# A change to a kernel

A Trainium2 kernel in raw Bass. Each change is traced through the code before it is run; then its result is given, and at the end why.

## The inputs

From the reference program:

~~~python
D_MODEL = 1024
BATCH = 1
SEQ = 256
DEPTH = 2
GRID_W = 64
CTX_LEN = 256
N_EVEN = (DEPTH + 1) // 2
N_ODD = DEPTH // 2
EPS = 1e-6
A_CH = D_MODEL // 2
CONV_K = 31
B_CH = D_MODEL // 2
B_HEADS = 8
B_HD = B_CH // B_HEADS
CHUNK = 128
IN_E = 2 * A_CH + 2 * B_CH
QK_NOPE = 128
QK_ROPE = 64
V_HD = 128
MLA_HEADS = D_MODEL // V_HD
Q_RANK = 384
KV_RANK = 256
IN_O = Q_RANK + KV_RANK + QK_ROPE
ROPE_AXIS = QK_ROPE // 2
ROPE_FREQS = ROPE_AXIS // 2
ROPE_BASE = 10000.0
Q_BLOCK = 128
ATTN_SCALE = (QK_NOPE + QK_ROPE) ** -0.5
D_FF = 2816
N_EXPERTS = 8
TOP_K = 2
D_EXPERT = 3584
DEPTH_2 = 1
HEAD_DIM = 64
ATTN_SCALE_2 = HEAD_DIM ** -0.5
SWA_HEADS = 8
SWA_KV_HEADS = 2
SWA_WINDOW = 128
SWA_Q = SWA_HEADS * HEAD_DIM
SWA_KV = SWA_KV_HEADS * HEAD_DIM
SSM_WIDTH = 512
SSM_GROUP = 16
SSM_GROUPS = SSM_WIDTH // SSM_GROUP
SSM_STATE = 64
DT_MIN = 0.001
DT_MAX = 0.1
MOBA_HEADS = 8
MOBA_KV_HEADS = 2
MOBA_BLOCK = 256
MOBA_TOPK = 3
MOBA_Q_CHUNK = 64
MOBA_Q = MOBA_HEADS * HEAD_DIM
def setup_inputs(seed=0):
    out = dict(first_inputs(seed))
    for name, value in second_inputs(seed + 1).items():
        if name != "x":
            out[name + "_2"] = value
    return out
def setup_inputs(seed=0):
    import zlib
    import numpy as np
    out = dict(_drawn_inputs(seed))
    spreads = {}
    factors = {'e_conv_b': 8.0,
     'e_ln_a_g': 7.093,
     'e_ln_a_b': 7.167,
     'e_ln_v_g': 8.0,
     'e_ln_v_b': 8.0,
     'e_b_s': 8.0,
     'o_g_q': 8.0,
     'o_g_kv': 8.0,
     'norm_mix_2': 5.911,
     'sinks_2': 77.425,
     'lam_re_2': 64.0,
     'lam_im_2': 37.52,
     'log_step_2': 39.384,
     'b_re_2': 52.28,
     'b_im_2': 53.024,
     'c_re_2': 52.872,
     'c_im_2': 51.68,
     'norm_ffn_2': 8.721,
     'norm_final_2': 22.541}
    for name, (base, spread) in spreads.items():
        noise = np.random.default_rng([zlib.crc32(name.encode()), seed]).standard_normal(out[name].shape)
        drawn = base * np.exp(spread * noise) if base else spread * noise
        out[name] = __import__('jax').numpy.asarray(drawn.astype(out[name].dtype))
    for name, factor in factors.items():
        out[name] = (out[name] * factor).astype(out[name].dtype)
    return out
~~~

## The kernel

This version passes the check below. Parts that the changes do not touch are left out, as marked.

~~~python
from contextlib import ExitStack
from dataclasses import dataclass
import numpy as np
import concourse.bass as bass
from concourse import mybir
F32 = mybir.dt.float32
F32R = mybir.dt.float32r
I32 = mybir.dt.int32
ALU = mybir.AluOpType
ACT = mybir.ActivationFunctionType
AX = mybir.AxisListType.X
P = 128
D = 1024
T = 256
KT = D // P
DEPTH = 2
EPS = 1e-6
CONV_K = 31
PAD = CONV_K // 2
B_HEADS = 8
MLA_HEADS = 8
NOPE, ROPE, V_HD = 128, 64, 128
Q_RANK, KV_RANK = 384, 256
MLA_SCALE = (NOPE + ROPE) ** -0.5
D_FF = 2816
FT = D_FF // P
N_EXPERTS = 8
D_EXPERT = 3584
ET = D_EXPERT // P
SPARE = 5
N_ITEMS = N_EXPERTS + SPARE
# ... lines 32 to 38 stand in the diff
SWA_WINDOW = 128
SSM_TILES = 16
UNITS = 2 * MLA_HEADS
S_BANKS = (0, 1, 2, 7)
def mla_unit(u):
    return 2 * (u // 4) + u % 2, P * (u // 2 % 2)
SSM_L = 128
FF2 = 4096
SLOPES = 2.0 ** (-8.0 * np.arange(1, N_HEADS2 + 1) / N_HEADS2)
RING = 3
SLOT = 4096
N_ADA = 24
CH_OUT0 = N_ADA
CH_UP, CH_DOWN, CH_KV, CH_Q, CH_UKV, CH_UQ, CH_WO = 26, 37, 43, 44, 45, 46, 48
N_FIRST = 50
TWO_PARTS = range(CH_UP, CH_DOWN)
UP_WIDE = 1024
UP_BLOCKS = -(-D_EXPERT // UP_WIDE)
HALVES, UP_HALVES = 42, 28
PLACES = 12
def up_half(m):
    block, r = divmod(m, 8)
    if block < UP_BLOCKS - 1:
        return block, r // 4, [2 * (r % 4), 2 * (r % 4) + 1]
    return block, r // 2, [4 * (r % 2) + k for k in range(4)]
def block_halves(block):
    return 8 if block < UP_BLOCKS - 1 else 4
def sub_block(block):
    return 512 if block < UP_BLOCKS - 1 else 256
def block_of_tile(i):
    return min(i // 8, UP_BLOCKS - 1)
LARGE, MIDDLE, LOW, SMALL = (64, 64, 32), (64, 32), (64,), (32,)
@dataclass(frozen=True)
class Group:
    first: int
    members: tuple
    up1: tuple
    up3: tuple
    turn: tuple
    down: tuple
    scatter: tuple
    gathered: tuple
    turn_after: tuple
    put_parts: int
    def parts(self):
        out, at = [], 0
        for j, widths in enumerate(self.members):
            for i, w in enumerate(widths):
                out.append((j, w, 64 * i, at))
                at += w
        return out
    def of_member(self, j):
        return [p for p, part in enumerate(self.parts()) if part[0] == j]
    def cap(self):
        return sum(sum(m) for m in self.members)
    def per_bank(self):
        fit = 512 // self.cap()
        return next(n for n in (8, 4, 3, 2) if n <= fit)
    def order(self):
        out = []
        for block in range(UP_BLOCKS):
            for j in range(len(self.members)):
                out += [(j, 8 * block + m) for m in range(block_halves(block))]
        return out + [(j, m) for j in range(len(self.members)) for m in range(UP_HALVES, HALVES)]
    def at(self, j, m):
        return self.order().index((j, m))
    def small_parts(self):
        return [p for p, part in enumerate(self.parts()) if part[1] == 32]
    def up_done(self, j, block, mat):
        return self.at(j, 8 * block + block_halves(block) // 2 * (mat + 1) - 1)
    def event(self, block, p):
        return block * len(self.parts()) + p
    def cross(self, block, p):
        small = self.small_parts()
        return block * len(small) + small.index(p)
    def turn_at(self, block, p):
        return self.up_done(self.parts()[p][0], block, 1) + self.turn_after[p]
    def turn_before(self, block, p):
        own = self.event(block, p)
        users = [self.event(b, q) for b in range(block + 1) for q in range(len(self.parts())) if self.turn[q] == self.turn[p]]
        return max((u for u in users if u < own), default=None)
    def downs(self):
        return self.at(0, UP_HALVES)
def one(first, widths, up1, up3, turn, down, gathered=(0, 1), put_parts=None):
# ... lines 123 to 132 stand in the diff
FLUSH_AT, ADD_AT, PUT_AT, PUT_SB_AT, SELECT_AT, GATHER_AFTER = 1, 3, 4, 5, 12, 5
def before(count, n=len(GROUPS)):
    return sum(count(g) for g in GROUPS[:n])
def events_of(g):
    return UP_BLOCKS * len(g.parts())
def crosses_of(g):
    return UP_BLOCKS * len(g.small_parts())
def halves_of(g):
    return HALVES * len(g.members)
STATIC_HALVES = before(halves_of)
LOOP_PLACES = [(STATIC_HALVES + j) % PLACES for j in range(7)]
STATIC_USES = [len(range(p, STATIC_HALVES, PLACES)) for p in range(PLACES)]
ADA_BANKS = (4, 5)
LNA_BANK = 6
ADA_FIRST = 4
ADA_PART = 4
COL_GROUPS = 4
Z_GROUPS = 16
def taps_after(m):
    first, last = (max(0, 2 * CONV_K * (n - 3) // (Z_GROUPS - 5)) for n in (m, m + 1))
    return range(first, last)
def ada_after(m):
    first, last = (ADA_FIRST + max(0, (N_ADA - ADA_FIRST) * (n - 2) // (Z_GROUPS - 2)) for n in (m, m + 1))
    return range(first, last)
def z_group(m):
    return (m // 2, m % 2) if m < 8 else (m % 4, m // 4)
C2_A, C2_B, C2_QA, C2_QM, C2_GATE, C2_SWA, C2_MOBA, C2_GLU, C2_SSM, C2_OUT, C2_FF1, C2_FF2 = (
    0, 1, 2, 3, 4, 10, 11, 12, 13, 14, 16, 24)
N_SECOND = 32
def parts(n):
    return 2 if n in TWO_PARTS else 1
def landed(n):
    return 16 * sum(parts(m) for m in range(n % RING, n + 1, RING))
def landed2(n):
    return 16 * sum(parts(m) for m in range(n % RING, N_FIRST, RING)) + 16 * (n // RING + 1)
QUARTER, SPLIT = SLOT // 4, 4
HALF = SLOT // 2
FU_PAIR = 4
FU_UP = FU_PAIR * FT
FU_DOWN = FT
FFN_FIRST = 2
def pair_used(p):
    return FU_PAIR * (p + 1) + SPLIT
def half_used(half):
    return FU_UP + FU_DOWN * (half + 1) + SPLIT
F2_CHUNKS = FF2 // 512
F2_UP = 4 * F2_CHUNKS
F2_PAIRS = FF2 // 256
F2_FIRST = 2
REGION = 28288
def columns(sizes):
    at, out = 0, {}
    for name, n in sizes:
        out[name] = (at, at + n)
        at += n
    return out, at
CONST_COLS, N_CONST = columns([("ident", P), ("tri", P), ("iota", P), ("iota8", 8), ("swa_dist", 384),
                               ("moba_dist", 384), ("rot", ROPE), ("cos", T), ("sin", T)])
PARAM_COLS, N_PARAM = columns([("c", 16), ("norm_g", 32), ("b_ada", 96), ("final_g", 8), ("norm_mix", 8),
                               ("norm_ffn", 8), ("norm_final", 8), ("conv_b", 4), ("ln_a_g", 4),
                               ("ln_a_b", 4), ("d_skip", 4), ("g_q", 3), ("g_kv", 2), ("conv_w", 4 * CONV_K),
                               ("lam_re", 16), ("lam_im", 16), ("log_step", 16), ("sinks", 8),
                               ("router", KT * N_EXPERTS)])
FAR = 1e33
NORMS = [(KT, 2, True), (KT, 2, True), (KT, 2, True), (2, 2, False), (3, 1, False), (KT, 1, True),
         (KT, 2, False), (KT, 1, False), (KT, 1, False)]
(N_MIX0, N_FFN0, N_MIX1, N_KV, N_Q, N_MOE, N_MIX2, N_FFN2, N_END2) = range(9)
NORM_BANK = {N_FFN0: 0}
FOLDED = {N_FFN0: (4, 1), N_MIX1: (4, 2), N_MOE: (KT - 1, 3), N_FFN2: (KT - 1, 4)}
def tiles_before(n):
    return sum(kt for kt, _, _ in NORMS[:n])
def modulated_before(n):
    return sum(kt for kt, _, mod in NORMS[:n] if mod)
X_MIX0, X_FFN0, X_MIX1, X_MOE, X_MIX2, X_FFN2 = (KT * i for i in range(1, 7))
PROJ = ([(C2_A, "dup", 0, ("ka", 0)), (C2_A, "dup", 64, ("ka", 1)), (C2_A, "tok", 128, ("va", 0)),
         (C2_A, "feat", 256, ("u", 0)), (C2_A, "feat", 384, ("u", 1)),
         (C2_B, "feat", 0, ("u", 2)), (C2_B, "feat", 128, ("u", 3)),
         (C2_B, "feat", 256, ("qm", 0)), (C2_B, "feat", 384, ("qm", 1))]
        + [(C2_QA, "feat", 128 * i, ("qa", i)) for i in range(4)]
        + [(C2_QM, "feat", 128 * i, ("qm", 2 + i)) for i in range(2)]
# ... lines 213 to 219 left out
def build(nc, A, out):
    with ExitStack() as ctx:
# ... lines 222 to 339 left out
        s_ht_ready = sem("ht_ready")
        s_he_ready = sem("he_ready")
# ... lines 342 to 384 left out
        psum = ctx.enter_context(nc.psum_tensor("psum", [P, 8, 512], F32))
# ... lines 386 to 705 left out
        def _(pe):
# ... lines 707 to 981 left out
            def gather(g, grp):
# ... lines 983 to 985 left out
                for k in range(KT):
                    b, at = grp.gathered[k // per], cap * (k % per)
# ... lines 988 to 1006 left out
            def turn(grp, block, p, ev):
                j, w, _, _ = grp.parts()[p]
                own, previous = grp.event(block, p), grp.turn_before(block, p)
                pe.wait_ge(s_eh_ready, ev + own + 1)
                if previous is not None:
                    pe.wait_ge(s_he_ready, ev + previous + 1)
                width = sub_block(block)
                inner = e_h[:, p, 0:width].rearrange("p (k s two) -> p k two s", s=P, two=2)
                for c in range(width // P):
                    eh = inner[:, c // 2, c % 2, :]
                    if w == 64:
                        mm = pe.transpose(psum[:, grp.turn[p], P * c:P * c + P], eh, ident)
                    elif c == 0:
                        mm = pe.matmul(psum[:, grp.turn[p], 0:64], eh[0:64, :], ident[0:64, 0:64], start=True, stop=True)
                    else:
                        mm = pe.transpose(psum[:, grp.turn[p], 64 * c:64 * c + 64], eh[0:64, :], ident[0:64, 0:64])
                mm.then_inc(s_ht_ready, 1)
            def experts(g, grp, ev, cr, hv, arrived, previous, following):
                parts = grp.parts()
                n = len(parts)
                pe.wait_ge(s_xg_ready, g + 1)
                for at, (j, m) in enumerate(grp.order()):
                    own = grp.of_member(j)
                    p, count = arrived(at)
                    pe.wait_ge(place_in[p], count)
                    place = half_place(p)
                    if m < UP_HALVES:
                        block, mat, ks = up_half(m)
                        width = sub_block(block)
                        w = place.rearrange("p (k n) -> p k n", k=len(ks))
                        if ks[0] == 0:
                            larges = [q for q in own if parts[q][1] == 64]
                            smalls = [q for q in own if parts[q][1] == 32]
                            if mat == 0:
                                if block and larges:
                                    pe.wait_ge(s_up_silu, ev + grp.event(block - 1, larges[-1]) + 1)
                                if smalls and grp.cross(block, smalls[0]):
                                    pe.wait_ge(s_up_cross, cr + grp.cross(block, smalls[0]))
                            else:
                                if grp.event(block, own[0]):
                                    pe.wait_ge(s_eh_ready, ev + grp.event(block, own[0]))
                                if block == 0 and j == 0 and previous:
                                    pe.wait_ge(s_y_added, 4 * g)
                        for q in own:
                            _, pw, _, slot0 = parts[q]
                            to = (grp.up3 if mat else grp.up1)[q]
                            for i, k in enumerate(ks):
                                for b in range(2):
                                    moving = w[:, i, width * b:width * b + width]
                                    if pw == 64:
                                        for tg in range(2):
                                            r = 64 * b + 32 * tg
                                            mm = pe.matmul(psum[r:r + 32, to, 0:width], x_full[:, k, slot0 + 32 * tg:slot0 + 32 * tg + 32],
                                                           moving, start=(k == 0), stop=(k == KT - 1))
                                    else:
                                        r = 32 * b + 64 * (k % 2)
                                        mm = pe.matmul(psum[r:r + 32, to, 0:width], x_full[:, k, slot0:slot0 + 32],
                                                       moving, start=(k < 2), stop=(k >= KT - 2))
                    else:
                        i0 = 2 * (m - UP_HALVES)
                        if i0 == 0:
                            banks = {grp.down[q] for q in own}
                            if banks & set(grp.up1):
                                pe.wait_ge(s_up_silu, ev + grp.event(UP_BLOCKS - 1, n - 1) + 1)
                            if banks & set(grp.up3):
                                pe.wait_ge(s_eh_ready, ev + grp.event(UP_BLOCKS - 1, n - 1) + 1)
                        if i0 % 8 == 0:
                            pe.wait_ge(s_he_ready, ev + grp.event(block_of_tile(i0), own[-1]) + 1)
                        for q in own:
                            _, pw, _, slot0 = parts[q]
                            for two in range(2):
                                i = i0 + two
                                for half in range(2):
                                    moving = place[:, D * two + 512 * half:D * two + 512 * half + 512]
                                    if pw == 64:
                                        for tg in range(2):
                                            r = 64 * half + 32 * tg
                                            mm = pe.matmul(psum[r:r + 32, grp.down[q], :], he[:, i, slot0 + 32 * tg:slot0 + 32 * tg + 32],
                                                           moving, start=(i == 0), stop=(i == ET - 1))
                                    else:
                                        r = 64 * half + 32 * two
                                        mm = pe.matmul(psum[r:r + 32, grp.down[q], :], he[:, i, slot0:slot0 + 32],
                                                       moving, start=(i < 2), stop=(i >= ET - 2))
                    mm.then_inc(s_half_used, 1)
                    if at == FLUSH_AT and previous:
                        scatter(g, previous, grp.scatter)
                    if at == PUT_AT:
                        if not previous:
                            pe.wait_ge(s_put_first, 1)
                        turn_put(grp.put_parts)
                    for block in range(UP_BLOCKS):
                        for q in range(n):
                            if at == grp.turn_at(block, q):
                                if block == 0 and q == 0:
                                    pe.wait_ge(s_put_sb, g + 1)
# ... lines 1102 to 1107 stand in the diff
            gather(0, GROUPS[0])
            for g, grp in enumerate(GROUPS):
                n0 = before(halves_of, g)
                experts(g, grp, before(events_of, g), before(crosses_of, g), n0,
                        lambda at: ((n0 + at) % PLACES, 16 * ((n0 + at) // PLACES + 1)),
                        GROUPS[g - 1].put_parts if g else 0, (GROUPS + (LAST,))[g + 1])
            pe.wait_ge(s_items_ready, 2)
            n_loop = pe.value_load(item_list[0:1, N_ITEMS:N_ITEMS + 1], min_val=1, max_val=1 + SPARE)
            with pe.Fori(0, n_loop) as i:
                experts(i + len(GROUPS), LAST, i * events_of(LAST) + before(events_of), i * crosses_of(LAST) + before(crosses_of),
                        i * HALVES + STATIC_HALVES,
                        lambda m: (LOOP_PLACES[m % 7], i * (16 * HALVES // 7) + 16 * (STATIC_USES[LOOP_PLACES[m % 7]] + m // 7 + 1)),
                        LAST.put_parts, LAST)
            scatter(n_loop + len(GROUPS), LAST.put_parts, LAST.scatter)
            norm(N_MIX2, sq_both, TAIL)
            def project(t):
                n, kind, c, _ = PROJ[t]
                if t in (ci[0] for ci in CHUNK_ITEMS):
                    pe.wait_ge(w_in[n % RING], landed2(n))
                if t == 1:
                    pe.wait_ge(s_norm_std, N_MIX2 + 1)
                if t >= 2:
                    pe.wait_ge(s_proj_sb, t - 1)
                w, b = slot(n), bank(6 + t % 2)
                if kind == "feat":
                    mm = group(b[:, 0:T], [(w[:, k, c:c + P], H[:, 0, k, :]) for k in range(KT)])
                elif kind == "dup":
                    for k in range(KT):
                        if t == 0:
                            pe.wait_ge(s_h_ready, tiles_before(N_MIX2) + k + 1)
                        for half in range(2):
                            mm = pe.matmul(b[64 * half:64 * half + 64, 0:T], w[:, k, c:c + HEAD], H[:, 0, k, :],
                                           start=(k == 0), stop=(k == KT - 1))
                else:
                    for i in range(2):
                        mm = group(b[:, i * P:(i + 1) * P], [(H[:, 0, k, i * P:(i + 1) * P], w[:, k, c:c + P]) for k in range(KT)])
                mm.then_inc(s_proj_ready, 1)
            def state_input(r):
                j = r // 2
                pe.wait_ge(s_proj_sb, U_ITEM[j] + 1)
                if r:
                    pe.wait_ge(s_xs_used, r)
                for v in range(2):
                    for i in range(2):
                        mm = pe.matmul(psum[:, 4 + v, i * T:(i + 1) * T], bb_T[:, v, 2 * r + i, :], u_T[:, j, :],
                                       start=True, stop=True)
                mm.then_inc(s_xs_ready, 1)
            def state_output(j):
                pe.wait_ge(s_hs_ready, 4 * (j + 1))
                pe.wait_ge(s_diag_ready, 1)
                if j:
                    pe.wait_ge(s_y_sb, j)
                pe.wait_ge(s_ao_sb, 2 * j + 1)
                pairs = [(c_wide[:, v, 4 * j + i, :], ssm_h[:, v, i, :]) for i in range(4) for v in range(2)]
                group(bank(3)[:, T:2 * T], pairs + [(diag_d[:, j, :], u_T[:, j, :])]).then_inc(s_y_psum, 1)
            def head_parts(a):
                q, k, v = (qa, ka, va) if a < 8 else (qm, km, vm)
                lo = 64 * (a % 2)
                return q[:, (a % 8) // 2, :], k, v, slice(lo, lo + 64), (a % 8) // 4
            def scores(a):
                q, k, _, rows, g = head_parts(a)
                if a >= 2:
                    pe.wait_ge(s_am_ready, a - 1)
                pe.matmul(bank(a % 2)[:, 0:P], q[rows, 0:P], k[rows, g, 0:P], start=True, stop=True)
                pe.matmul(bank(a % 2)[:, P:P + T], q[rows, P:T], k[rows, g, :], start=True, stop=True).then_inc(s_as_ready, 1)
            def turn2(a):
                pe.wait_ge(s_ap_ready, a + 1)
                if a:
                    pe.wait_ge(s_apt_sb, a)
                for i in range(3):
                    mm = pe.transpose(psum[:, 2, i * P:(i + 1) * P], p2[:, a % 2, i * P:(i + 1) * P], ident)
                mm.then_inc(s_apt_ready, 1)
            def values(a):
                _, _, v, rows, g = head_parts(a)
                pe.wait_ge(s_apt_sb, a + 1)
                if a >= 2 and a % 2 == 0:
                    pe.wait_ge(s_ao_sb, a // 2)
                    pe.wait_ge(s_y_sb, (a // 2 + 1) // 2)
                w = [v[:, i, g * HEAD:(g + 1) * HEAD] for i in range(2)]
                pt = [pT2[:, a % 2, i * P:(i + 1) * P] for i in range(3)]
# ... lines 1188 to 1300 left out
        def _(act):
# ... lines 1302 to 1501 left out
            def tokens(g, grp):
                act.wait_ge(s_gather_ready, g + 1)
                cap, per = grp.cap(), grp.per_bank()
                for b in range(-(-KT // per)):
                    k0, k1 = per * b, min(per * b + per, KT)
                    a = act.activation(x_full[:, k0:k1, 0:cap], bank(grp.gathered[b])[:, 0:cap * (k1 - k0)].rearrange("p (k s) -> p k s", s=cap),
                                       ACT.Copy)
                a.then_inc(s_xg_ready, 1)
            def inner_turned(grp, block, p, ev):
                _, w, _, slot0 = grp.parts()[p]
                c, b = sub_block(block) // P, 2
                act.wait_ge(s_ht_ready, ev + grp.event(block, p) + 1)
                tiles = slice(8 * block, 8 * block + b * c)
                act.activation(he[:, tiles, slot0:slot0 + w].rearrange("p (b c) w -> p c b w", b=b),
                               bank(grp.turn[p])[:, 0:b * c * w].rearrange("p (c b w) -> p c b w", c=c, b=b),
                               ACT.Copy).then_inc(s_he_ready, 1)
# ... lines 1518 to 1523 left out
            def experts(g, grp, ev, cr, hv, previous, following):
                parts = grp.parts()
                for at, (j, m) in enumerate(grp.order()):
                    if at == FLUSH_AT and previous:
                        flush_even(previous, hv)
                    for block in range(UP_BLOCKS):
                        for q in range(len(parts)):
# ... lines 1531 to 1534 left out
                            if block:
                                act.wait_ge(s_ht_ready, ev + grp.event(block - 1, q) + 1)
# ... lines 1537 to 1548 left out
                    for block in range(UP_BLOCKS):
                        for q in range(len(parts)):
                            if at == grp.turn_at(block, q):
                                inner_turned(grp, block, q, ev)
                    if at == grp.downs() + GATHER_AFTER:
                        tokens(g + 1, following)
            act.wait_ge(s_items_ready, 1)
            tokens(0, GROUPS[0])
            for g, grp in enumerate(GROUPS):
                experts(g, grp, before(events_of, g), before(crosses_of, g), before(halves_of, g),
# ... lines 1559 to 1561 left out
            with act.Fori(0, n_loop) as i:
                experts(i + len(GROUPS), LAST, i * events_of(LAST) + before(events_of), i * crosses_of(LAST) + before(crosses_of),
# ... lines 1564 to 1675 left out
        def _(dve):
# ... lines 1677 to 1728 left out
            for t, place in enumerate(SLOT_PLACE):
# ... lines 1730 to 2007 left out
            for t in range(2):
                for part, width in enumerate(MIDDLE):
# ... lines 2010 to 2104 left out
            def experts(g, grp, ev, cr, hv, previous, following, following_first):
                parts = grp.parts()
                for at, (j, m) in enumerate(grp.order()):
# ... lines 2108 to 2111 left out
                    for block in range(UP_BLOCKS):
                        width = sub_block(block)
                        for q in range(len(parts)):
                            done = grp.up_done(parts[q][0], block, 0)
                            if at == done + 1 and parts[q][1] == 32:
                                dve.wait_ge(s_half_used, hv + done + 1)
                                s = grp.cross(block, q)
                                if s:
                                    last = (block, grp.small_parts()[-2]) if q == grp.small_parts()[-1] and len(grp.small_parts()) > 1 else (
                                        block - 1, grp.small_parts()[-1])
                                    dve.wait_ge(s_up_silu, ev + grp.event(*last) + 1)
                                both_rows(0, grp.up1[q], width).then_inc(s_up_cross, 1)
                    for block in range(UP_BLOCKS):
                        width = sub_block(block)
                        for q in range(len(parts)):
                            done = grp.up_done(parts[q][0], block, 1)
                            if at == done + 1:
# ... lines 2129 to 2135 left out
                                dve.wait_ge(s_up_silu, ev + grp.event(block, q) + 1)
                                dve.tensor_tensor(e_h[rows, q, 0:width], e_h[rows, q, 0:width], other, ALU.mult).then_inc(s_eh_ready, 1)
                    if at == SELECT_AT:
                        dve.wait_ge(s_put_turned, g + 1)
                        select(following, following_first)
            dve.wait_ge(s_y_zero, 1)
            for g, grp in enumerate(GROUPS):
                following = (GROUPS + (LAST,))[g + 1]
                experts(g, grp, before(events_of, g), before(crosses_of, g), before(halves_of, g),
                        GROUPS[g - 1] if g else None, following, following.first)
            dve.wait_ge(s_items_ready, 2)
            n_loop = dve.value_load(item_list[0:1, N_ITEMS:N_ITEMS + 1], min_val=1, max_val=1 + SPARE)
            with dve.Fori(0, n_loop) as i:
                experts(i + len(GROUPS), LAST, i * events_of(LAST) + before(events_of), i * crosses_of(LAST) + before(crosses_of),
# ... lines 2150 to 2460 left out
~~~

## The check

Each version is built for the chip and then run in the instruction-level simulator with its race detector on. The run must end, and the outputs must be finite and agree with the reference within bounds. A version can fail by a data race, a semaphore race, a deadlock, NaN or inf, wrong values, a read of memory that it has not written, or a refusal by the build. The simulator fills memory that was never written with NaN and refuses most reads of bytes that still belong to an earlier tile.

## Change 1, to the kernel above

~~~diff
--- before.py
+++ after.py
@@ -32,7 +32,7 @@
 PLACE_CAPS = (96, 160, 96, 96, 96, 64, 32, 32)
 SPARE_CAP = 96
 LEVELS = 2
-SLOT_PLACE = (0, 6, 1, 7, 2, 3, 5, 4)
+SLOT_PLACE = (0, 2, 6, 1, 7, 3, 5, 4)
 HEAD = 64
 SCALE2 = HEAD ** -0.5
 N_HEADS2 = 16
@@ -123,10 +123,9 @@
     return Group(first, (widths,), up1, up3, turn, down, (2, 3, 4, 5), gathered, (2, 2, 3)[:len(widths)],
                  put_parts or len(widths))
 GROUPS = (one(0, MIDDLE, (0, 1), (2, 3), (4, 5), (6, 7)),
-          one(1, SMALL, (0,), (2,), (4,), (7,)),
-          Group(2, (LARGE, SMALL), (0, 1, 6, 6), (2, 3, 7, 7), (4, 5, 4, 5), (0, 1, 6, 7), (2, 3, 4, 5), (0, 1, 2, 3), (3, 3, 6, 2), 4),
-          Group(4, (MIDDLE,), (2, 3), (0, 1), (4, 5), (6, 7), (0, 1, 4, 5), (2, 3), (2, 2), 2),
-          one(5, MIDDLE, (0, 1), (2, 3), (4, 5), (6, 7)),
+          Group(1, (MIDDLE, SMALL), (0, 1, 1), (2, 3, 3), (4, 5, 4), (7, 2, 3), (2, 3, 4, 5), (0, 1), (2, 3, 2), 3),
+          Group(3, (LARGE, SMALL), (0, 1, 6, 6), (2, 3, 7, 7), (4, 5, 4, 5), (0, 1, 6, 7), (2, 3, 4, 5), (0, 1, 6, 5), (3, 3, 6, 2), 4),
+          Group(5, (MIDDLE,), (2, 3), (0, 1), (4, 5), (6, 7), (0, 1, 4, 5), (2, 3), (2, 2), 2),
           one(6, LOW, (0,), (2,), (4,), (6,), put_parts=2))
 LAST = one(7, MIDDLE, (0, 1), (2, 3), (4, 5), (6, 7))
 TAIL = (0, 1, 4, 5, 2, 3, 6, 7)
@@ -1102,6 +1101,8 @@
                                 turn(grp, block, q, ev)
                     if at == grp.downs() + GATHER_AFTER:
                         pe.wait_ge(s_eh_ready, ev + events_of(grp))
+                        if set(following.gathered) & set(grp.turn):
+                            pe.wait_ge(s_he_ready, ev + events_of(grp))
                         gather(g + 1, following)
             pe.wait_ge(s_items_ready, 1)
             pe.wait_ge(s_htok_sb, 4)
~~~

### Trace

1. Hunks in order.
   - `SLOT_PLACE` becomes (0, 2, 6, 1, 7, 3, 5, 4).
   - `GROUPS` goes from six to five. Items 1 and 2 form a three-part group: up1 (0,1,1), up3 (2,3,3), turn (4,5,4), down (7,2,3), scatter (2,3,4,5), turn_after (2,3,2), put_parts 3.
   - The LARGE group takes items 3 and 4, gathered (0,1,6,5). `Group(5, MIDDLE)` now precedes LOW.
   - PE adds a wait on `s_he_ready` before `gather` when the next group's gather banks meet this group's turn banks.

2. Do the capacities match? `PLACE_CAPS` at the new places gives 96, 96, 32, 160, 32, 96, 64, 96. The groups are MIDDLE, MIDDLE+SMALL, LARGE+SMALL, MIDDLE, LOW, then LAST MIDDLE. All eight agree. Static members are 1+2+2+1+1 = 7, so `STATIC_HALVES` stays 294 and `LOOP_PLACES` is unchanged.

3. Shapes of new group 1. Parts are (0,64,0,0), (0,32,64,64), (1,32,0,96). The cap is 128, `per_bank` is 4, and eight k tiles fill banks 0 and 1. For group 2 the cap is 192, `per_bank` is 2, and four banks of 384 columns are named. Both `gather` and `tokens` index `grp.gathered`.

4. Order. Block 0 has j0 at 0..7 and j1 at 8..15; block 3 has 48..51 and 52..55; downs are 56..69 and 70..83. Turns fall at 9, 10, 17, then 25, 26, 33, and last 53, 54, 57. That is event order, so the `s_ht_ready` counts keep their meaning.

5. Parts 1 and 2 share up1 bank 1. Can PE overwrite it early? At 8, `cross(0,2)`=1 makes PE wait for the first cross. At 16, `cross(1,1)`=2 waits for the cross of (0,2); at 24 the value is 3. DVE issues these at 4, 12, 20, 28. The cross at 12 waits for silu event (0,1), the one at 20 for (0,2). No cycle: by its printed wait, silu (1,1) needs only the turn at 10.

6. up3 bank 3 is shared too. At 12 PE waits `s_eh_ready` for ev+2, which covers event (0,1). At 20 it waits for ev+3, which DVE reaches at its position 16. In the last block, j1's mat 1 at 54 waits for ev+11, which covers (3,1). Each reuse is ordered.

7. Turn bank 4 serves parts 0 and 2. `turn_before(0,2)` is event 0 and `turn_before(1,0)` is event 2, so PE waits for `s_he_ready` ev+1 and ev+3. Bank 5 waits for its own preceding block. ACT drains at the same positions, so progress holds.

8. Downs write 7 and 2, then 3. Banks 2 and 3 are in up3, so PE waits for `s_eh_ready` ev+12 at 56. The last eh is DVE's position 56, after half 55; it does not need the turn at 57. At 68 the down needs the event from the turn at 54. No deadlock.

9. Gather for group 2 is at 61, into 0, 1, 6, 5. Every eh is done, hence every silu and cross on 0 and 1. Bank 5 last held turn (3,1), issued at 54; the new wait for ev+12 covers ACT's read. ACT performs the drain of 57 before its `tokens` at 61. Does anyone still read bank 6? Group 0's down output there is flushed for the scatter at 1, and `s_y_added` was awaited at 4. Group 2 starts with `s_xg_ready`, so `tokens` has finished before ups on 0, 1, 6 or scatter on 5.

10. Could group 2's scatter into banks 2 and 3 overtake the flush of group 1's down banks 2 and 3? The bodies of `scatter` and the flushes are left out. The group after LARGE already scatters into banks 0 and 1, which held the LARGE downs, so overlap is an existing pattern. There, however, bank 0 is part 0; here bank 2 is part 1. A per-part wait would make a difference that cannot be seen. Three parts also split two even and one odd, and counts 1, 2 and 4 existed.

11. Remaining neighbours. Group 3 to LOW gathers bank 0, an up3 bank, after all eh events; LOW needs one bank. Group 3's downs are 6 and 7, and LOW scatters to 2..5. LOW's put_parts of 2 still matches the loop. For LAST, {0,1} and {4,5} do not meet, so no new wait enters the loop. `e_h` index 2 and `he` slots up to 128 fit inside what LARGE uses.

12. Weighing. No printed line yields a failure. The riskiest new access is the gather into bank 5, closed by `pe.wait_ge(s_he_ready, ev + events_of(grp))`. The residue is the unseen flush and scatter order over banks 7, 2, 3, where a data race would be the likeliest failure. The forecast is a pass.

Verdict before the run: it passes the check (chance of passing: 77 in 100).

### Result

The version passed the check. It also gave the right result on a Trainium2 chip.

## Why change 1 passed

A near version failed with a data race:

~~~text
PsumBankConflict: PSUM bank conflict (core 0): PE WRITE(psum) and the earlier Activation READ(psum) both use PSUM bank 5, partitions 0-31, and nothing orders them: the earlier instruction is Activation instruction #484 and engine PE is only synchronized with Activation instructions through #483.
Prior Instruction I-13327 : ACT Activation wait:S[ht_ready]>=19 out=[dt.float32@region_set+16960:[[28288, 128], [192, 2], [384, 2], [1, 32]]] in=[dt.float32@psum_set+2560:[[4096, 128], [1, 128]], 0, 1, 0] func=ActivationFunctionType.Copy  update:S[he_ready]++1
[cut]
~~~

From that version to this one:

~~~diff
--- before.py
+++ after.py
@@ -1102,4 +1102,6 @@
                     if at == grp.downs() + GATHER_AFTER:
                         pe.wait_ge(s_eh_ready, ev + events_of(grp))
+                        if set(following.gathered) & set(grp.turn):
+                            pe.wait_ge(s_he_ready, ev + events_of(grp))
                         gather(g + 1, following)
             pe.wait_ge(s_items_ready, 1)
~~~

The weakest place is the gather for the `(LARGE, SMALL)` group, which the new table sends to `(0, 1, 6, 5)` while the group before it turns through `(4, 5, 4)`. PE issues it at half 56 + 5 = 61. Bank 5 last held turn (3,1), issued at 54, and Activation must have read it.

Before 61, PE's other waits on `s_he_ready` do not reach that read. The turn of (3,2) asks for event (3,0), and the down waits at 56 and 60 ask for events (0,1) and (1,1). Event (3,1) is first asked for at 68. `pe.wait_ge(s_eh_ready, ev + events_of(grp))` counts the vector products, not the copies out of the turn bank.

The near version lacks only the two added lines, and its message fits. `wait:S[ht_ready]>=19` is ev 8 + event 10 + 1, so block 3, part 1. `psum_set+2560` is bank 5, and 128 columns are 2 · 2 · 32. Here `{0, 1, 6, 5}` and `{4, 5}` meet in 5, so PE waits for `s_he_ready` at 8 + 12 = 20 first. The message states the rule: a PE write and an Activation read of one bank need an order. The Trainium skill's PSUM page says the same per bank and quadrant.

The trace in hindsight. The forecast was right. Step 9 decided it: it names bank 5, the turn at 54, the gather at 61 and the wait that covers Activation's read, and the near run confirms that pair. The positions in steps 4 to 8 recount correctly. No printed line contradicts a step.

Step 5's "needs only the turn at 10" rests partly on left-out lines, since the silu's other waits are not printed. Step 10 leaned on the unseen flush and scatter code and on the guess "two even and one odd". The pass settles its doubt over banks 7, 2 and 3 for the checker, and the right result on the chip shows no harm there.

To carry over. When a group table points the next group's gather at a bank that the current group uses for turns, count which `s_he_ready` event PE has waited for before the gather; a wait on `s_eh_ready` need not cover the last read out of the turn bank, and here it did not.
